# Two-layer conditioned transformer with mixed attention heads and routed experts

A Trainium2 kernel in raw Bass, and a series of changes to it. Each change is traced through the code, then its result is given.

The kernel gives every engine its own instruction stream and orders the streams with counted semaphores. Two layers of attention and the first layer's feed-forward work run first, with weights streamed through seven ring slots. A router then picks two of eight experts per token, and the PE gathers the chosen rows through the matrix `sel`. The expert loop runs four slices of 896 hidden columns per expert in one of four size classes, and several of its semaphores rise by 4 per slice, so their thresholds have the form `4 * J + ...`. Hidden values pass from `hs` through a PE transpose and a Scalar copy into `hsT`, `down` accumulates into `bank[4]` to `bank[7]`, and the Vector engine adds the scattered result into `yacc` and clears these banks for the next expert.

## The inputs

The reference program's inputs, by name, type and shape:

~~~text
x: float32 [1, 256, 1024]
c: float32 [1, 1024]
w_ada: float32 [2, 1024, 6144]
b_ada: float32 [2, 6144]
g_mix: float32 [2, 1024]
w_in: float32 [2, 1024, 3656]
g_heads: float32 [2, 16, 64]
w_out: float32 [2, 1024, 1024]
g_ffn: float32 [2, 1024]
w_ff_gate: float32 [1, 1024, 2816]
w_ff_up: float32 [1, 1024, 2816]
w_ff_down: float32 [1, 2816, 1024]
w_router: float32 [1, 1024, 8]
w_exp_gate: float32 [1, 8, 1024, 3584]
w_exp_up: float32 [1, 8, 1024, 3584]
w_exp_down: float32 [1, 8, 3584, 1024]
g_final: float32 [1024]
~~~

## The kernel

This version passes the check below. Parts that the changes do not touch are left out, as marked.

~~~python
from contextlib import ExitStack
import numpy as np
import concourse.bass as bass
from concourse import mybir
F32 = mybir.dt.float32
I32 = mybir.dt.int32
U32 = mybir.dt.uint32
ALU = mybir.AluOpType
ACT = mybir.ActivationFunctionType
AX_X = mybir.AxisListType.X
P = 128
T = 256
D = 1024
KC = D // P
DEPTH = 2
HD = 64
NH = 4
MIX = 4
QKV = 3 * NH * HD
IH = 8
DSA_K = T // 4
FF = 2816
NE = 8
FE = 3584
EPS = 1e-6
CW = 512
HC = CW // 2
SLOTS = 7
FJ = -(-FF // CW)
ES = 4
EW = FE // ES
EH = EW // 2
ET = EW // P
KP = KC // 2
BIG = 1e30
ARENA = 8800
TAKEN = -3e38
SQ = P + T
ALIBI = 12
C_IDENT, C_ONES, C_TRIU, C_NEGTRI, C_NEGONES, C_SLOT = (i * P for i in range(6))
C_FIRST = 2 * P
C_STICK = C_SLOT + T
C_CAUSAL = C_STICK + SQ
C_IOTA = C_CAUSAL + SQ
C_END = C_IOTA + NE
ADA = 6 * D // CW
GATES = (4, 5, 10, 11)
STICK, SPARSE, DILATED, LOCAL = range(MIX)
SEQ = (STICK, DILATED, LOCAL, SPARSE)
SLOPE_NO = {SPARSE: 0, DILATED: 1, LOCAL: 2}
TOPK_STEPS = DSA_K // 8
# ... lines 52 to 54 left out
    def add(*steps):
        out.extend(steps)
    def proj(*g):
        add(*(("proj", x) for x in g))
    def ada_sum(whole=True):
        i = next(late, None)
        if i is not None:
            add(("sum", i))
            if whole:
                rest()
    def rest():
        add(*[("rest", i) for what, i in out if what == "sum" and ("rest", i) not in out])
    def ada():
        add(*[("ada", i) for what, i in out if what == "sum" and ("ada", i) not in out])
# ... lines 69 to 134 left out
def group_key(l, g):
    if g < 5:
        return ("idxq" if g < 4 else "idxkw", l, 0)
    s, t = divmod(g - 5, 5)
    return ("qk" if t < 4 else "v", l, SEQ[s])
# ... lines 140 to 155 left out
PLANS = [plan(l) for l in range(DEPTH)]
STREAM = stream()
BASE = len(STREAM)
SHIFT = -BASE % SLOTS
PLACE = {key: ((i + SHIFT) % SLOTS, (i + SHIFT) // SLOTS) for i, key in enumerate(STREAM)}
FIRST_USE = {s: min(u for a, u in PLACE.values() if a == s) for s in range(SLOTS)}
ADA_SPLIT = 6
def ada_after(l, at):
    i = STREAM.index(at) + 1
    out = []
    while i < len(STREAM) and STREAM[i][0] == "ada":
        out.append(STREAM[i])
        i += 1
    return out
ADA_ORDER = [k for k in STREAM if k[0] == "ada"]
ADA_NO = {k: n for n, k in enumerate(ADA_ORDER)}
CAPS = (64, 96, 160)
UNITS = {1: [("half", 0)], 2: [("half", 0), ("quarter", 64)], 3: [("wide", 0), ("quarter", 128)],
         4: [("wide", 0), ("wide", 128)]}
ITEMS = {n: sum(2 if kind == "wide" else 1 for kind, _ in units) for n, units in UNITS.items()}
# ... lines 176 to 200 left out
def build(nc, x, c, w_ada, b_ada, g_mix, w_in, g_heads, w_out, g_ffn, w_ff_gate, w_ff_up, w_ff_down,
          w_router, w_exp_gate, w_exp_up, w_exp_down, g_final, ctab_in, btab_in, out):
    with ExitStack() as ctx:
        def sb(name, shape, dt=F32):
            return ctx.enter_context(nc.sbuf_tensor(name, shape, dt))
        def sem(name):
            return ctx.enter_context(nc.semaphore(name))
# ... lines 208 to 226 left out
        def part(n):
            At.at += n
            assert At.at <= ARENA
            return arena[:, At.at - n:At.at]
# ... lines 231 to 239 left out
        relu = zb[:, 0:2]
        neg = eb[:, 0:2]
        ex = eb[:, 2:4]
        pt = zb[:, 0:2]
        sq = zb[:, 2:4].rearrange("p h n -> p (h n)")[:, 0:2 * T].rearrange("p (b n) -> p b n", b=2)
        iw = part(16).rearrange("p (b h) -> p b h", b=2)
        v8 = part(8)
        mn = part(24).rearrange("p (b h) -> p b h", b=2)
        den = part(24).rearrange("p (b h) -> p b h", b=2)
        rden = part(24).rearrange("p (b h) -> p b h", b=2)
        At.at = 0
        ffT = part(2 * 4 * T).rearrange("p (b t n) -> p b t n", b=2, t=4)
        fsg = part(2 * T).rearrange("p (b n) -> p b n", b=2)
        At.at = 0
        ys = part(2 * D).rearrange("p (q n) -> p q n", q=2)
        yacc = part(2 * D).rearrange("p (b n) -> p b n", b=2)
        sel = part(2 * 2 * T).rearrange("p (b n) -> p b n", b=2)
        selg = part(2 * T).rearrange("p (b n) -> p b n", b=2)
        selgT = part(2 * T).rearrange("p (q n) -> p q n", q=2)
        lg = part(2 * NE).rearrange("p (b e) -> p b e", b=2)
        top = part(2 * NE).rearrange("p (b e) -> p b e", b=2)
        topi = sb("topi", [P, 2, 8], U32)
        topf = part(2 * NE).rearrange("p (b e) -> p b e", b=2)
        oh = part(4 * NE).rearrange("p (b k e) -> p b k e", b=2, k=2)
        at = part(4 * NE).rearrange("p (b k e) -> p b k e", b=2, k=2)
        chosen = part(2 * NE).rearrange("p (b e) -> p b e", b=2)
        gt = part(8).rearrange("p (b e) -> p b e", b=2)
        pos = part(2 * (NE + 1)).rearrange("p (b r) -> p b r", b=2)
        gate = part(2 * (NE + 1)).rearrange("p (b r) -> p b r", b=2)
        total = part(NE)
        counts = part(3 * NE)
        first = part(4 * 12).rearrange("p (a r) -> p a r", a=4)
        place = part(2 * 2 * 2).rearrange("p (h b k) -> p h b k", h=2, b=2)
        route = part(2 * (NE + 1)).rearrange("p (a r) -> p a r", a=2)
        wr = arena[:, ARENA - KC * NE:].rearrange("p (c e) -> p c e", c=KC)
        route_i = sb("route_i", [P, 2, NE + 1], I32)
        flat = ring.rearrange("p s n -> p (s n)")
        eg = flat[:, 0:KC * EW].rearrange("p (c n) -> p c n", c=KC)
        eu = flat[:, KC * EW:2 * KC * EW].rearrange("p (c n) -> p c n", c=KC)
        ed = flat[:, 2 * KC * EW:2 * KC * EW + ET * D].rearrange("p (c n) -> p c n", c=ET)
        TAIL = 2 * KC * EW + ET * D
        xall = flat[:, TAIL:TAIL + KC * 3 * T].rearrange("p (c n) -> p c n", c=KC)
        xsT = hT
        moe = bt.rearrange("p a n -> p (a n)")[:, D:]
        sg = moe[:, 0:2 * EH].rearrange("p (b n) -> p b n", b=2)
        hs = moe[:, 2 * EH:4 * EH].rearrange("p (b n) -> p b n", b=2)
        hsT = moe[:, 4 * EH:4 * EH + 2 * EW].rearrange("p (b n) -> p b n", b=2)
        def class_of(eng, r):
            return eng.value_load(route_i[0:1, 1, bass.ds(r, 1)], min_val=1, max_val=4)
        gfin = bt[:, 0:3, :].rearrange("p a n -> p (a n)")[:, 0:D]
        bank = [ctx.enter_context(nc.psum_tensor(f"bank{i}", [P, CW], F32)) for i in range(8)]
        full = [sem(f"full{i}") for i in range(SLOTS)]
        s_const, s_const2 = sem("const_in"), sem("late_const_in")
        s_tab, s_x, s_rows = sem("tables_in"), sem("x_in"), sem("rows_in")
        s_wr, s_gfin, s_out = sem("router_in"), sem("gfinal_in"), sem("out_done")
        setup_t, setup_c = sem("setup_transposed"), sem("setup_copied")
        cond_r = sem("cond_ready")
        acc_r, ada_p, ada_c = sem("ada_sums"), sem("ada_product"), sem("ada_copied")
        ss_r, sq_r, xn_r = sem("square_sums"), sem("root"), sem("xn_ready")
        tr_p, tr_v, tr_a = sem("transposed"), sem("transposed_copied_v"), sem("transposed_copied_a")
        proj_p, proj_c = sem("projected"), sem("projected_copied")
# ... lines 301 to 315 left out
        g_used, u_used, d_used = sem("gate_pieces_used"), sem("up_pieces_used"), sem("down_pieces_used")
        eg_p, eu_p, esg_a, eh_v = sem("expert_gate"), sem("expert_up"), sem("expert_silu"), sem("expert_hidden")
        et_p, et_a, ey_p = sem("expert_hidden_t"), sem("expert_hidden_t_copied"), sem("expert_out")
        selg_v, sgt_p, sgt_v = sem("scatter_weights"), sem("scatter_transposed"), sem("scatter_matrix")
        ys_a, ys_v, sct_p = sem("expert_out_copied_a"), sem("expert_out_copied_v"), sem("scattered")
        yzero_v, yacc_v = sem("banks_cleared"), sem("y_summed")
        dv, fin_a, fin_v = sem("vector_chain"), sem("final_act"), sem("final_ready")
        ident = ct[:, C_IDENT:C_IDENT + P]
        ones = ct[:, C_ONES:C_ONES + P]
        def slot(key, n):
            return ring[:, PLACE[key][0], 0:KC * n].rearrange("p (c n) -> p c n", c=KC)
        def slot_rows(key, nr):
            return ring[:, PLACE[key][0], 0:nr * D].rearrange("p (c n) -> p c n", c=nr)
        def arrived(eng, key):
            s, u = PLACE[key]
            eng.wait_ge(full[s], 16 * (u - FIRST_USE[s] + 1))
        def released(key):
            kind, l, i = key
            turn = SEQ.index(i) if kind in ("qk", "v") else 0
            return {"ada": (ada_p, ADA_NO.get(key, 0) + 1), "idxq": (proj_p, 25 * l + 4), "idxkw": (proj_p, 25 * l + 5),
                    "qk": (proj_p, 25 * l + 9 + 5 * turn), "v": (proj_p, 25 * l + 10 + 5 * turn),
                    "wout": (wo_p, 4 * l + 3 + i), "ffg": (gu_p, min(4 * i + 4, FF // P)),
                    "ffu": (gu_p, min(4 * i + 4, FF // P)), "ffd": (y_p, i + 1 + 3 * (i == FJ - 1))}[kind]
        def released_by(lo, hi):
            return [released(key) for key in STREAM[-SLOTS:] if PLACE[key][0] * KC * CW < hi
                    and (PLACE[key][0] + 1) * KC * CW > lo]
        def done(n, i):
            return i + 1 if i < ITEMS[n] - 1 else 4
        def share(n, i):
            return 1 if i < ITEMS[n] - 1 else 5 - ITEMS[n]
        def before_last(n, i):
            return 1 if i < ITEMS[n] - 2 else 5 - ITEMS[n]
        def norm_no(l, which):
            return 3 * l + which
        def ff_tiles(j):
            return (min(FF, (j + 1) * CW) - j * CW) // P
# ... lines 352 to 375 left out
            def load(key):
                s, u = PLACE[key]
                n = STREAM.index(key)
                if n >= SLOTS:
                    sp.wait_ge(*released(STREAM[n - SLOTS]))
                src, dst = source(key)
                sp.dma_start(dst, src).then_inc(full[s], 16)
# ... lines 383 to 398 left out
            def room(J, lo, hi, used, n):
                if J == 0:
                    for s, n in released_by(lo, hi):
                        sp.wait_ge(s, n)
                else:
                    sp.wait_ge(used, n)
# ... lines 405 to 429 left out
        def _(pe):
# ... lines 431 to 468 left out
            def turned(no):
                pe.wait_ge(tr_v, 4 * (no + 1))
                pe.wait_ge(tr_a, 4 * (no + 1))
            def group(G):
                if G >= 2:
                    pe.wait_ge(proj_c, G - 1)
                return bank[G % 2]
# ... lines 476 to 481 left out
            for l in range(DEPTH):
# ... lines 483 to 509 left out
                def half(h):
                    return slice(HD * (h % 2), HD * (h % 2) + HD)
                def values(s):
                    return vAB[:, s] if s < 2 else vCD[:, s - 2]
                def index_scores(h):
                    if h == 0:
                        pe.wait_ge(proj_c, 25 * l + 5)
                    if h >= 4:
                        pe.wait_ge(is_a, IH * l + h - 3)
                    o = bank[4 + h % 4]
                    mm(o[:, 0:P], iq[half(h), h // 2, 0:P], ik[half(h), 0:P], start=True, stop=True)
                    mm(o[:, P:SQ], iq[half(h), h // 2, P:T], ik[half(h), :], start=True, stop=True).then_inc(is_p, 1)
                def stick_scores(h):
                    pe.wait_ge(is_a, IH * l + 5 + h)
                    pe.wait_ge(proj_c, 25 * l + 9)
                    q, k = qkT[half(h), 0, h // 2, :], qkT[half(h), 0, 2 + h // 2, :]
                    mm(bank[4 + h][:, 0:T], k[:, 0:P], q, start=True, stop=True)
                    mm(bank[4 + h][:, T:SQ], k[:, P:T], q[:, P:T], start=True, stop=True).then_inc(z_p, 1)
# ... lines 528 to 536 left out
                def pv(m, h, wt, o):
                    v = values(m)
                    mm(o[:, h * HD:(h + 1) * HD], wt[:, 0:P], v[:, 0, h * HD:(h + 1) * HD], start=True, stop=True)
                    dst = o[:, T + h * HD:T + (h + 1) * HD]
                    mm(dst, wt[:, P:T], v[:, 0, h * HD:(h + 1) * HD], start=True, stop=False)
                    return mm(dst, wt[:, T:SQ], v[:, 1, h * HD:(h + 1) * HD], start=False, stop=True)
                def out_bank(m):
                    if 4 * l + m:
                        pe.wait_ge(o_v, 4 * l + m)
                def stick_out():
                    pe.wait_ge(proj_c, 25 * l + 10)
                    for h in range(NH):
                        pe.wait_ge(stA_a, NH * l + h + 1)
                        if h == 0:
                            out_bank(0)
                        last = pv(0, h, zb[:, h, :], bank[3])
                    last.then_inc(o_p, 1)
                def score(n):
                    m, h = 1 + n // NH, n % NH
                    N = ALIBI * l + n
# ... lines 557 to 565 left out
                def turn_weights(n):
                    N = ALIBI * l + n
# ... lines 568 to 574 left out
                def apply(n):
                    m, h = 1 + n // NH, n % NH
                    pe.wait_ge(pt_c, ALIBI * l + n + 1)
                    if h == 0:
                        pe.wait_ge(proj_c, 25 * l + 10 + 5 * m)
                        out_bank(m)
                    pv(m, h, pt[:, n % 2, :], bank[3]).then_inc(o_p, 1)
# ... lines 582 to 656 left out
            pe.wait_ge(sel_v, 2)
            for k in range(KC):
                for b in range(2):
                    last = mm(bank[k][:, :], xn[:, b, k * P:(k + 1) * P], sel[:, b, :], start=(b == 0), stop=(b == 1))
                last.then_inc(gat_p, 1)
            def hidden(J, n, i, a, unit, c=0):
                kind, t0 = unit
                w, o, last_item = (eg, eu)[a], bank[a], i == ITEMS[n] - 1
                for k in range(KC):
                    if i == 0 and k % 2 == 0:
                        pe.wait_ge((full_g, full_u)[a][k // 2], 16 * J + 16)
                    if kind == "wide":
                        last = mm(o[:, 0:EH], xsT[:, k, t0:t0 + P], w[:, k, c * EH:(c + 1) * EH],
                                  start=(k == 0), stop=(k == KC - 1))
                    else:
                        for c2 in range(2):
                            last = mm(o[64 * c2:64 * c2 + 64, 0:EH], xsT[:, k, t0:t0 + 64],
                                      w[:, k, c2 * EH:(c2 + 1) * EH], start=(k == 0), stop=(k == KC - 1))
                    if last_item and k % 2:
                        last.then_inc((g_used, u_used)[a], 1)
                    elif (n == 1 and k == KC - 2) or (not last_item and k == KC - 1):
                        last.then_inc((eg_p, eu_p)[a], 3 if n == 1 else before_last(n, i))
            def quarter(t0, ks):
                for k in ks:
                    for q, w in enumerate((eg, eg, eu, eu)):
                        last = mm(bank[2][32 * q:32 * q + 32, 0:EH], xsT[:, k, t0:t0 + 32],
                                  w[:, k, (q % 2) * EH:(q % 2 + 1) * EH], start=(k == 0), stop=(k == KC - 1))
                        if k % 2 and q % 2:
                            last.then_inc(u_used if q == 3 else g_used, 1)
            def turn_hidden(J, n, i, kind, o, c=0):
                if kind != "quarter":
                    pe.wait_ge(eh_v, 4 * J + done(n, i))
                rows_ = slice(64, P) if kind == "quarter" else slice(0, P)
                h, one_ = hs[rows_, i % 2, :], ident[rows_, rows_]
                m = 64 if kind == "quarter" else P
                for t in range(3):
                    nc.tensor.transpose(o[:, t * m:(t + 1) * m], h[:, t * P:(t + 1) * P], one_)
                if kind == "wide":
                    last = mm(o[64 * c:64 * c + 64, 3 * P:4 * P], h[:, 3 * P:EH], ident, start=True, stop=True)
                else:
                    for c2 in range(2):
                        last = mm(o[64 * c2:64 * c2 + 64, 3 * m:3 * m + m // 2], h[:, 3 * P:EH],
                                  one_[:, c2 * m // 2:(c2 + 1) * m // 2], start=True, stop=True)
                last.then_inc(et_p, share(n, i))
            def down(J, n, u, tiles, items):
                kind = UNITS[n][u][0]
                for i in items:
                    pe.wait_ge(et_a, 4 * J + done(n, i))
                for t in tiles:
                    if u == 0 and t % 3 == 0:
                        pe.wait_ge(full_d[t // 3], (32 if t == 6 else 16) * J + (32 if t == 6 else 16))
                    if kind == "wide":
                        for hf in range(2):
                            last = mm(bank[4 + 2 * u + hf][:, :], hsT[:, u, t * P:(t + 1) * P],
                                      ed[:, t, hf * CW:(hf + 1) * CW], start=False, stop=True, skip_group_check=True)
                    else:
                        m, parts = (64, 2) if kind == "half" else (32, 4)
                        at_ = (t % 3) * 2 * m + (t // 3) * m if t < 6 else 6 * m
                        for c in range(parts):
                            last = mm(bank[4 + 2 * u][m * c:m * c + m, 0:D // parts], hsT[:, u, at_:at_ + m],
                                      ed[:, t, c * (D // parts):(c + 1) * (D // parts)], start=False, stop=True,
                                      skip_group_check=True)
                    if u == len(UNITS[n]) - 1 and t in (2, 5, 6):
                        last.then_inc(d_used, 1)
            ALL = range(ET)
            def step(r, J, n):
                A = UNITS[n][0]
                B = UNITS[n][1] if len(UNITS[n]) > 1 else None
                if n == 1:
                    hidden(J, n, 0, 0, A)
                    hidden(J, n, 0, 1, A)
                    turn_hidden(J, n, 0, "half", bank[3])
                    pe.wait_ge(yzero_v, r + 1)
                    down(J, n, 0, ALL, (0,))
                elif n == 2:
                    hidden(J, n, 0, 0, A)
                    hidden(J, n, 0, 1, A)
                    quarter(B[1], range(0, 6))
                    turn_hidden(J, n, 0, "half", bank[3])
                    quarter(B[1], range(6, KC))
                    pe.wait_ge(yzero_v, r + 1)
                    down(J, n, 0, range(0, 4), (0,))
                    pe.wait_ge(eh_v, 4 * J + done(n, 1))
                    down(J, n, 0, range(4, 5), ())
                    turn_hidden(J, n, 1, "quarter", bank[7])
                    down(J, n, 0, range(5, ET), ())
                    down(J, n, 1, ALL, (1,))
                elif n == 3:
                    hidden(J, n, 0, 0, A, 0)
                    hidden(J, n, 0, 1, A, 0)
                    pe.wait_ge(esg_a, 4 * J + done(n, 0))
                    hidden(J, n, 1, 0, A, 1)
                    turn_hidden(J, n, 0, "wide", bank[3], 0)
                    hidden(J, n, 1, 1, A, 1)
                    quarter(B[1], range(0, 6))
                    turn_hidden(J, n, 1, "wide", bank[7], 1)
                    quarter(B[1], range(6, KC))
                    pe.wait_ge(yzero_v, r + 1)
                    down(J, n, 0, range(0, 4), (0, 1))
                    pe.wait_ge(eh_v, 4 * J + done(n, 2))
                    down(J, n, 0, range(4, 5), ())
                    turn_hidden(J, n, 2, "quarter", bank[3])
                    down(J, n, 0, range(5, ET), ())
                    down(J, n, 1, ALL, (2,))
                else:
                    hidden(J, n, 0, 0, A, 0)
                    hidden(J, n, 0, 1, A, 0)
                    pe.wait_ge(esg_a, 4 * J + done(n, 0))
                    hidden(J, n, 1, 0, A, 1)
                    turn_hidden(J, n, 0, "wide", bank[2], 0)
                    hidden(J, n, 1, 1, A, 1)
                    pe.wait_ge(esg_a, 4 * J + done(n, 1))
                    hidden(J, n, 2, 0, B, 0)
                    turn_hidden(J, n, 1, "wide", bank[3], 1)
                    hidden(J, n, 2, 1, B, 0)
                    pe.wait_ge(esg_a, 4 * J + done(n, 2))
                    hidden(J, n, 3, 0, B, 1)
                    pe.wait_ge(et_a, 4 * J + done(n, 0))
                    turn_hidden(J, n, 2, "wide", bank[2], 0)
                    hidden(J, n, 3, 1, B, 1)
                    pe.wait_ge(yzero_v, r + 1)
                    down(J, n, 0, ALL, (0, 1))
                    turn_hidden(J, n, 3, "wide", bank[3], 1)
                    down(J, n, 1, ALL, (2, 3))
            def scatter(r, n):
                tiles = range(2 if n > 2 else 1)
                pe.wait_ge(selg_v, r + 1)
                for q in tiles:
                    for b in range(2):
                        last = nc.tensor.transpose(bank[0][:, q * T + b * P:q * T + (b + 1) * P],
                                                   selg[:, b, q * P:(q + 1) * P], ident)
                last.then_inc(sgt_p, 1)
                pe.wait_ge(ys_v, r + 1)
                pe.wait_ge(ys_a, r + 1)
                for b in range(2):
                    for hf in range(2):
                        for q in tiles:
                            last = mm(bank[4 + 2 * b + hf][:, :], selgT[:, q, b * P:(b + 1) * P],
                                      ys[:, q, hf * CW:(hf + 1) * CW], start=(q == 0), stop=(q == tiles[-1]))
                        last.then_inc(sct_p, 1)
            pe.wait_ge(route_v, 1)
# ... lines 798 to 806 left out
        def _(ve):
            ts, tt, stt = nc.vector.tensor_scalar, nc.vector.tensor_tensor, nc.vector.scalar_tensor_tensor
            ttr = nc.vector.tensor_tensor_reduce
            count = {}
            def signal(ins, s):
                ins.then_inc(s, 1)
                count[s.name] = count.get(s.name, 0) + 1
            def own(s):
                ve.wait_ge(s, count[s.name])
            def then(ins):
                signal(ins, dv)
                own(dv)
            def ada_sum(key, chunks=None):
# ... lines 820 to 822 left out
                for k in chunks or range(end):
                    if k:
                        ins = stt(acc[:, :], w[:, k, :], cond[:, k:k + 1], acc[:, :], ALU.mult, ALU.add)
                    else:
                        ve.wait_ge(cond_r, 1)
                        if n:
                            ve.wait_ge(ada_p, n)
                        arrived(ve, key)
                        ins = ts(acc[:, :], w[:, 0, :], cond[:, 0:1], None, ALU.mult)
                    if k < end - 1:
                        then(ins)
                    else:
                        signal(ins, acc_r)
            def ada_take(key):
# ... lines 837 to 849 left out
                if i // 2 in (1, 4):
                    then(ins)
                    w = i // 2 // 4
                    g0 = 96 + 16 * w + 8 * l + 4 * (i % 2)
                    ins = stt(acol[:, l, w, 4 * (i % 2):4 * (i % 2) + 4], part, 1.0, cols[:, g0:g0 + 4],
                              ALU.add, ALU.mult)
                signal(ins, ada_c)
            taken = [0]
            def ada_take_all(keys):
                while taken[0] <= ADA_NO[keys[-1]]:
                    ada_take(ADA_ORDER[taken[0]])
                    taken[0] += 1
            def ada(keys, wait=True):
                for key in keys:
                    if ADA_NO[key]:
                        ada_take_all([ADA_ORDER[ADA_NO[key] - 1]])
                    ada_sum(key)
                if wait and keys:
                    ada_take_all(keys)
            def norm(no, b):
                ve.wait_ge(sq_r, 2 * no + b + 1)
                then(nc.vector.reciprocal(st[:, 4 + b:5 + b], st[:, 2 + b:3 + b]))
                signal(ts(xn[:, b, :], xs[:, b, :], st[:, 4 + b:5 + b], None, ALU.mult), xn_r)
            def turned(no):
                l, which = no // 3, no % 3
                if which != 1:
                    own(ada_c)
                for k in (0, 1, 4, 5):
# ... lines 878 to 880 left out
                    if which == 1:
                        ins = ts(hT[:, k, :], src, cols[:, 128 + 8 * l + k:129 + 8 * l + k], None, ALU.mult)
                    else:
                        w = which // 2
                        ins = ts(hT[:, k, :], src, acol[:, l, w, k:k + 1],
                                 mcol[:, l, 24 * w + k:24 * w + k + 1], ALU.mult, ALU.add)
                    signal(ins, tr_v)
            def add_to_x(kind, hf, b, n):
                tmp = zb.rearrange("p h n -> p (h n)")[:, (n % 2) * CW:(n % 2 + 1) * CW]
                own(ada_c)
                if count.get(x_v.name, 0) > 1:
                    ve.wait_ge(x_v, count[x_v.name] - 1)
                then(tt(tmp, bank[4 + 2 * hf + b][:, :], gates[:, kind, hf * CW:(hf + 1) * CW], ALU.mult))
                part = xs[:, b, hf * CW:(hf + 1) * CW]
                signal(tt(part, part, tmp, ALU.add), x_v)
# ... lines 896 to 901 left out
            def biased(l, n):
                N = ALIBI * l + n
# ... lines 904 to 915 left out
            def weights_out(l, n):
                ve.wait_ge(pt_p, ALIBI * l + n + 1)
                if n >= 2:
                    ve.wait_ge(o_p, 13 * l + 1 + n - 1)
                signal(nc.vector.tensor_copy(pt[:, n % 2, :], bank[6 + n % 2][:, 0:SQ]), pt_c)
            def head_sums(m, o):
                own(o_v)
                then(tt(sq, o, o, ALU.mult))
                signal(nc.vector.tensor_reduce(st[:, 8:40].rearrange("p (b a) -> p b a", b=2)[:, :, m * NH:(m + 1) * NH],
                                               sq.rearrange("p b (a d) -> p b a d", d=HD), AX_X, ALU.add), hr_v)
# ... lines 926 to 939 left out
            def index_sum(l, h):
                ve.wait_ge(is_a, IH * l + h + 1)
                if h:
                    own(is_v)
                elif l == 0:
                    ve.wait_ge(s_const2, 16)
                before = sc[:, 0, :] if h else ct[:, C_CAUSAL:C_CAUSAL + SQ]
                r = relu[:, h % 2, :]
                stt(sc[:, 0, 0:P], r[:, 0:P], iw[:, 0, h:h + 1], before[:, 0:P], ALU.mult, ALU.add)
                signal(stt(sc[:, 0, P:SQ], r[:, P:SQ], iw[:, 1, h:h + 1], before[:, P:SQ], ALU.mult, ALU.add), is_v)
            def top8(t):
                if t == 0:
# ... lines 952 to 956 left out
                if t == TOPK_STEPS - 1:
                    then(ts(selm, sc[:, 0, :], TAKEN / 2, BIG, ALU.is_gt, ALU.mult))
            for l in range(DEPTH):
                if l == 0:
# ... lines 961 to 963 left out
                for what, n in PLANS[l]:
# ... lines 965 to 978 left out
                    elif what == "sp":
                        own(z_v)
                        ve.wait_ge(ze_a, 3 * l + 3)
                        for h in range(NH):
                            signal(stt(eb[:, h, :], zb[:, h, :], 0.0, eb[:, h, :], ALU.max, ALU.add), sp_r)
                    elif what == "suf":
                        own(sp_r)
# ... lines 986 to 1012 left out
                        if j >= 2:
                            ve.wait_ge(y_p, j - 1)
                        for t in range(ff_tiles(j)):
                            ve.wait_ge(sg_a, n + 1)
                            signal(tt(ffT[:, j % 2, t, :], fsg[:, n % 2, :], bank[n % 2][:, T:2 * T], ALU.mult), h_v)
                            n += 1
                            if t % 2 == 0:
                                ada(ada_after(l, ("ffu", 0, j))[t // 2:t // 2 + 1], wait=False)
                    ada_take_all([("ada", 1, 8)])
                    for n in range(4):
                        ve.wait_ge(y_p, FJ + n)
                        add_to_x(1, n % 2, n // 2, n)
                        if n == 2:
                            norm(2, 0)
                    own(x_v)
            slots = ct[:, C_SLOT:C_SLOT + T]
            ve.wait_ge(r_p, 1)
            signal(nc.vector.memset(first, 0.0), dv)
            then(nc.vector.tensor_copy(lg, bank[0][:, 0:2 * NE].rearrange("p (b e) -> p b e", b=2)))
            for b in range(2):
                then(nc.vector.max(top[:, b, :], lg[:, b, :]))
                then(nc.vector.max_index(topi[:, b, :], top[:, b, :], lg[:, b, :]))
            then(nc.vector.tensor_copy(topf, topi[:, :, :]))
            for b in range(2):
                for k in range(2):
                    then(ts(oh[:, b, k, :], ct[:, C_IOTA:C_IOTA + NE], topf[:, b, k:k + 1], None, ALU.is_equal))
            signal(tt(chosen, oh[:, :, 0, :], oh[:, :, 1, :], ALU.add), sel_v)
            signal(tt(gt[:, :, 0], top[:, :, 1], top[:, :, 0], ALU.subtract), r_v)
            own(sel_v)
            ve.wait_ge(r_p, 2)
            then(nc.vector.tensor_copy(counts, bank[1][:, 0:3 * NE]))
            cum = counts[:, 0:2 * NE].rearrange("p (b e) -> p b e", b=2)
            sums = counts[:, 2 * NE:3 * NE]
            then(nc.vector.tensor_copy(first[:, 0, 5:12], sums[:, 0:NE - 1]))
            for n in range(3):
                then(tt(first[:, n + 1, 4:12], first[:, n, 4:12], first[:, n, 4 - (1 << n):12 - (1 << n)], ALU.add))
            starts = first[:, 3, 4:12]
            then(tt(pos[:, :, 0:NE], cum, starts.unsqueeze(1).to_broadcast([P, 2, NE]), ALU.add))
            then(tt(at, oh, pos[:, :, 0:NE].unsqueeze(2).to_broadcast([P, 2, 2, NE]), ALU.mult))
            then(nc.vector.tensor_reduce(place[:, 0], at, AX_X, ALU.add))
            then(ts(place[:, 1], place[:, 0], -float(T), None, ALU.add))
            for k in range(2):
                for h in range(2):
                    for b in range(2):
                        dst, p_ = sel[:, b, h * T:(h + 1) * T], place[:, h, b, k:k + 1]
                        if k:
                            ins = stt(dst, slots, p_, dst, ALU.is_equal, ALU.add)
                        else:
                            ins = ts(dst, slots, p_, None, ALU.is_equal)
                        if (h, b) != (1, 1) or k == 0:
                            signal(ins, dv)
                if k == 0:
                    own(dv)
            signal(ins, sel_v)
            signal(tt(pos[:, :, 0:NE], cum, chosen, ALU.mult), dv)
            then(ts(total, sums, float(CAPS[0]), 1.0, ALU.is_gt, ALU.add))
            for cap in CAPS[1:]:
                then(stt(total, sums, float(cap), total, ALU.is_gt, ALU.add))
            signal(nc.vector.memset(route, 0.0), dv)
            signal(nc.vector.memset(pos[:, :, NE:NE + 1], 0.0), dv)
            signal(nc.vector.memset(gate[:, :, NE:NE + 1], 0.0), dv)
            own(dv)
            signal(nc.vector.tensor_copy(route[:, 0, 0:NE], starts), dv)
            then(nc.vector.tensor_copy(route[:, 1, 0:NE], total))
            signal(nc.vector.tensor_copy(route_i[:, :, :], route), route_v)
            own(route_v)
            ve.wait_ge(r_a, 1)
            then(ts(gt[:, :, 2], gt[:, :, 1], 1.0, None, ALU.add))
            then(nc.vector.reciprocal(gt[:, :, 2], gt[:, :, 2]))
            then(tt(gt[:, :, 3], gt[:, :, 1], gt[:, :, 2], ALU.mult))
            for b in range(2):
                then(ts(gate[:, b, 0:NE], oh[:, b, 0, :], gt[:, b, 2:3], None, ALU.mult))
                then(stt(gate[:, b, 0:NE], oh[:, b, 1, :], gt[:, b, 3:4], gate[:, b, 0:NE], ALU.mult, ALU.add))
            signal(nc.vector.memset(xall[:, :, 2 * T:], 0.0), dv)
            for k in range(0, KC, 2):
                ve.wait_ge(gat_p, k + 1)
                signal(ts(xall[:, k, 0:2 * T], bank[k][:, :], acol[:, 1, 1, k:k + 1], mcol[:, 1, 24 + k:25 + k],
                          ALU.mult, ALU.add), dv)
            own(dv)
            ve.wait_ge(xall_a, KC // 2)
            def window(r):
                t0 = 0 if isinstance(r, int) else \
                    ve.value_load(route_i[0:1, 0, bass.ds(r, 1)], min_val=0, max_val=2 * T)
                nc.vector.tensor_copy(xsT[:, :, :], xall[:, :, bass.ds(t0, T)]).then_inc(xsT_v, 1)
            def scatter_weights(r):
                for b in range(2):
                    last = ts(selg[:, b, :], slots, pos[:, b, bass.ds(r, 1)], gate[:, b, bass.ds(r, 1)],
                              ALU.is_equal, ALU.mult)
                last.then_inc(selg_v, 1)
            def clear_banks():
                for i in range(4):
                    last = nc.vector.memset(bank[4 + i][:, :], 0.0)
                last.then_inc(yzero_v, 1)
            def up_ready(J, n, i):
                if i == ITEMS[n] - 1:
                    ve.wait_ge(u_used, 4 * J + 4)
                else:
                    ve.wait_ge(eu_p, 3 * J + (i + 1 if i < ITEMS[n] - 2 else 3))
            def step(J, n):
                i = 0
                for kind, _ in UNITS[n]:
                    for c in range(2 if kind == "wide" else 1):
                        ve.wait_ge(esg_a, 4 * J + done(n, i))
                        up_ready(J, n, i)
                        rows_, o = (slice(64, P), bank[2]) if kind == "quarter" else (slice(0, P), bank[1])
                        tt(hs[rows_, i % 2, :], sg[rows_, i % 2, :], o[rows_, 0:EH], ALU.mult).then_inc(eh_v, share(n, i))
                        i += 1
            def expert_end(r, n):
                window(r + 1)
                tiles = 2 if n > 2 else 1
                ve.wait_ge(sgt_p, r + 1)
                last = nc.vector.tensor_copy(selgT[:, 0:tiles, :].rearrange("p q n -> p (q n)"), bank[0][:, 0:tiles * T])
                if n > 1:
                    ve.wait_ge(d_used, 3 * ES * r + 3 * ES)
                if n in (2, 3):
                    s0, q = (64, 0) if n == 2 else (0, 1)
                    for c in range(4):
                        last = nc.vector.tensor_copy(ys[s0:s0 + 32, q, c * T:(c + 1) * T],
                                                     bank[6][32 * c:32 * c + 32, 0:T])
                elif n == 4:
                    for hf in range(2):
                        last = nc.vector.tensor_copy(ys[:, 1, hf * CW:(hf + 1) * CW], bank[6 + hf][:, :])
                last.then_inc(ys_v, 1)
            window(0)
            clear_banks()
            scatter_weights(0)
            signal(nc.vector.memset(ys, 0.0), dv)
            signal(nc.vector.memset(yacc, 0.0), yacc_v)
            with ve.Fori(0, NE) as r:
                which = class_of(ve, r)
                for n in range(1, 5):
                    with ve.If(which == n):
                        with ve.Fori(0, ES) as s:
                            step(r * ES + s, n)
                        expert_end(r, n)
                ve.wait_ge(yacc_v, 4 * r + 1)
                for b in range(2):
                    for hf in range(2):
                        ve.wait_ge(sct_p, 4 * r + 2 * b + hf + 1)
                        y_ = yacc[:, b, hf * CW:(hf + 1) * CW]
                        tt(y_, y_, bank[4 + 2 * b + hf][:, :], ALU.add).then_inc(yacc_v, 1)
                ve.wait_ge(yacc_v, 4 * r + 5)
                clear_banks()
                scatter_weights(r + 1)
            ve.wait_ge(yacc_v, 4 * NE + 1)
            for b in range(2):
                then(tt(yacc[:, b, :], yacc[:, b, :], gates[:, 1, :], ALU.mult))
                signal(tt(xs[:, b, :], xs[:, b, :], yacc[:, b, :], ALU.add), x_v)
            own(x_v)
            ve.wait_ge(s_gfin, 16)
            for b in range(2):
                ve.wait_ge(sq_r, 9 + b)
                then(nc.vector.reciprocal(st[:, 4 + b:5 + b], st[:, 2 + b:3 + b]))
                stt(xn[:, b, :], xs[:, b, :], st[:, 4 + b:5 + b], gfin, ALU.mult, ALU.mult).then_inc(fin_v, 1)
        @block.scalar
        def _(ae):
            act = nc.scalar.activation
            eps, one = epst[:, 0:1], epst[:, 1:2]
            def norm(no, x_ready):
                if no in (2, 4):
                    act(st[:, 5 + no // 2:6 + no // 2], epst[:, 1:2], ACT.Sqrt)
                for b in range(2):
                    x_ready(b)
                    act(xn[:, b, :], xs[:, b, :], ACT.Square, accum_out=st[:, b:b + 1]).then_inc(ss_r, 1)
                    ae.wait_ge(ss_r, 2 * no + b + 1)
                    act(st[:, 2 + b:3 + b], st[:, b:b + 1], ACT.Sqrt, bias=eps, scale=1.0 / D).then_inc(sq_r, 1)
            def turned(no, scales):
                l, which = no // 3, no % 3
                ae.wait_ge(ada_c, ADA_NO[scales] + 1)
                for k in (2, 3, 6, 7):
                    g = k // 2
                    ae.wait_ge(tr_p, 4 * no + g + 1)
# ... lines 1185 to 1192 left out
            def copied(l, g):
                G = 25 * l + g
# ... lines 1195 to 1198 left out
                elif g == 4:
                    act(ik, o[:, 0:T], ACT.Copy)
                    ins = act(iw.rearrange("p b h -> p (b h)"), o[:, T:T + 2 * IH], ACT.Copy,
                              scale=float(HD ** -0.5 * IH ** -0.5))
                else:
                    s, t = divmod(g - 5, 5)
# ... lines 1205 to 1210 left out
            def exps(l, n):
                N = ALIBI * l + n
# ... lines 1213 to 1261 left out
            def silu(J, n, i):
                if i == ITEMS[n] - 1:
                    ae.wait_ge(g_used, 4 * J + 4)
                else:
                    ae.wait_ge(eg_p, 3 * J + (i + 1 if i < ITEMS[n] - 2 else 3))
                if UNITS[n][-1][0] == "quarter" and i == ITEMS[n] - 1:
                    ins = act(sg[64:P, i % 2, :], bank[2][0:64, 0:EH], ACT.Silu)
                else:
                    ins = act(sg[:, i % 2, :], bank[0][:, 0:EH], ACT.Silu)
                ins.then_inc(esg_a, share(n, i))
            def turned_hidden(J, n, i, u, c, o):
                kind = UNITS[n][u][0]
                ae.wait_ge(et_p, 4 * J + done(n, i))
                if kind == "wide":
                    act(hsT[:, u, 3 * c * P:3 * (c + 1) * P], o[:, 0:3 * P], ACT.Copy)
                    ins = act(hsT[64 * c:64 * c + 64, u, 6 * P:7 * P], o[64 * c:64 * c + 64, 3 * P:4 * P], ACT.Copy)
                else:
                    m = 7 * (64 if kind == "half" else 32)
                    ins = act(hsT[:, u, 0:m], o[:, 0:m], ACT.Copy)
                ins.then_inc(et_a, share(n, i))
            def step(J, n):
                if n == 1:
# ... lines 1284 to 1306 left out
            def expert_end(r, n):
                ae.wait_ge(d_used, 3 * ES * r + 3 * ES)
                for hf in range(2):
                    if UNITS[n][0][0] == "half":
                        ins = act(ys[0:64, 0, hf * CW:(hf + 1) * CW], bank[4][64 * hf:64 * hf + 64, :], ACT.Copy)
                    else:
                        ins = act(ys[:, 0, hf * CW:(hf + 1) * CW], bank[4 + hf][:, :], ACT.Copy)
                ins.then_inc(ys_a, 1)
# ... lines 1315 to 1323 left out
def kernel(**inputs):
# ... lines 1325 to 1331 left out
    args = [nc.dram_tensor(n, a.shape, F32, kind="ExternalInput").ap() for n, a in arrays.items()]
    args.append(nc.dram_tensor("out", (1, T, D), F32, kind="ExternalOutput").ap())
# ... lines 1334 to 1337 left out
~~~

## The check

Each version is built for the chip and then run in the instruction-level simulator with its race detector on. The run must end, and the outputs must be finite and agree with the reference within bounds. A version can fail by a data race (a PSUM bank conflict among them), a semaphore race, a deadlock, NaN or inf, wrong values, a read of memory that it has not written, or a refusal by the build. The simulator fills memory that was never written with NaN and refuses most reads of bytes that still belong to an earlier tile.

## Change 1, to the kernel above

This one passes the check and is taken as given; a later change starts from it.

~~~diff
--- before.py
+++ after.py
@@ -700,8 +700,9 @@
                 last.then_inc(et_p, share(n, i))
             def down(J, n, u, tiles, items):
                 kind = UNITS[n][u][0]
-                for i in items:
-                    pe.wait_ge(et_a, 4 * J + done(n, i))
+                if tiles[0] == 0:
+                    for i in items:
+                        pe.wait_ge(et_a, 4 * J + done(n, i))
                 for t in tiles:
                     if u == 0 and t % 3 == 0:
                         pe.wait_ge(full_d[t // 3], (32 if t == 6 else 16) * J + (32 if t == 6 else 16))
~~~

## Change 2, to the kernel above

~~~diff
--- before.py
+++ after.py
@@ -684,8 +684,7 @@
                         if k % 2 and q % 2:
                             last.then_inc(u_used if q == 3 else g_used, 1)
             def turn_hidden(J, n, i, kind, o, c=0):
-                if kind != "quarter":
-                    pe.wait_ge(eh_v, 4 * J + done(n, i))
+                pe.wait_ge(eh_v, 4 * J + done(n, i))
                 rows_ = slice(64, P) if kind == "quarter" else slice(0, P)
                 h, one_ = hs[rows_, i % 2, :], ident[rows_, rows_]
                 m = 64 if kind == "quarter" else P
@@ -735,11 +734,9 @@
                     turn_hidden(J, n, 0, "half", bank[3])
                     quarter(B[1], range(6, KC))
                     pe.wait_ge(yzero_v, r + 1)
-                    down(J, n, 0, range(0, 4), (0,))
-                    pe.wait_ge(eh_v, 4 * J + done(n, 1))
-                    down(J, n, 0, range(4, 5), ())
+                    down(J, n, 0, range(0, 5), (0,))
                     turn_hidden(J, n, 1, "quarter", bank[7])
-                    down(J, n, 0, range(5, ET), ())
+                    down(J, n, 0, range(5, ET), (0,))
                     down(J, n, 1, ALL, (1,))
                 elif n == 3:
                     hidden(J, n, 0, 0, A, 0)
~~~

The change moves the quarter's `eh_v` wait into `turn_hidden`, drops the separate wait in the `n == 2` step, merges tiles 0 to 4 into one `down`, and names item 0 for the later tiles. Two things are to be checked: whether `turn_hidden` reads the quarter's `hs` only after `eh_v` covers its write, and whether tile 4 of `down` has its operands ready without the earlier wait.

For `n == 2` the Vector engine adds `share(2, 0)` = 1 to `eh_v` for item 0 and 5 - 2 = 3 for the quarter, which it writes into `hs[64:P, 1, :]`. `turn_hidden(J, n, 1, "quarter", bank[7])` now starts by waiting for 4J + `done(2, 1)` = 4J + 4, a value that needs the quarter's increment. The transposes stand behind that wait.

The wait can end. The Vector write needs `u_used` at 4J + 4 and the quarter's Silu needs `g_used` at 4J + 4; `quarter` adds 1 to each at k = 1, 3, 5 and 7, all issued earlier. For `n == 3` the separate wait stays and the new one repeats its value, 4J + 4.

Tile 4 reads `hsT[:, 0, 192:256]` and `ed[:, 4, ...]`. Item 0's single activation writes columns 0:448, and the merged call waits for its `et_a` count, 4J + 1. The loop waits for `full_d[1]` at t = 3, and `yzero_v` covers the cleared `bank[4]`. The tile touches no `hs`, so `eh_v` ordered nothing for it. The `(0,)` on tiles 5 and 6 repeats a count already reached.

Verdict: it passes the check.

Result: the version passed the check.

## Change 3, on top of change 1

~~~diff
--- before.py
+++ after.py
@@ -267,7 +267,6 @@
         pos = part(2 * (NE + 1)).rearrange("p (b r) -> p b r", b=2)
         gate = part(2 * (NE + 1)).rearrange("p (b r) -> p b r", b=2)
         total = part(NE)
-        counts = part(3 * NE)
         first = part(4 * 12).rearrange("p (a r) -> p a r", a=4)
         place = part(2 * 2 * 2).rearrange("p (h b k) -> p h b k", h=2, b=2)
         route = part(2 * (NE + 1)).rearrange("p (a r) -> p a r", a=2)
@@ -738,9 +737,9 @@
                     pe.wait_ge(yzero_v, r + 1)
                     down(J, n, 0, range(0, 4), (0,))
                     pe.wait_ge(eh_v, 4 * J + done(n, 1))
-                    down(J, n, 0, range(4, 5), ())
+                    down(J, n, 0, range(4, 5), (0,))
                     turn_hidden(J, n, 1, "quarter", bank[7])
-                    down(J, n, 0, range(5, ET), ())
+                    down(J, n, 0, range(5, ET), (0,))
                     down(J, n, 1, ALL, (1,))
                 elif n == 3:
                     hidden(J, n, 0, 0, A, 0)
@@ -755,9 +754,9 @@
                     pe.wait_ge(yzero_v, r + 1)
                     down(J, n, 0, range(0, 4), (0, 1))
                     pe.wait_ge(eh_v, 4 * J + done(n, 2))
-                    down(J, n, 0, range(4, 5), ())
+                    down(J, n, 0, range(4, 5), (0, 1))
                     turn_hidden(J, n, 2, "quarter", bank[3])
-                    down(J, n, 0, range(5, ET), ())
+                    down(J, n, 0, range(5, ET), (0, 1))
                     down(J, n, 1, ALL, (2,))
                 else:
                     hidden(J, n, 0, 0, A, 0)
@@ -1041,10 +1040,8 @@
             signal(tt(gt[:, :, 0], top[:, :, 1], top[:, :, 0], ALU.subtract), r_v)
             own(sel_v)
             ve.wait_ge(r_p, 2)
-            then(nc.vector.tensor_copy(counts, bank[1][:, 0:3 * NE]))
-            cum = counts[:, 0:2 * NE].rearrange("p (b e) -> p b e", b=2)
-            sums = counts[:, 2 * NE:3 * NE]
-            then(nc.vector.tensor_copy(first[:, 0, 5:12], sums[:, 0:NE - 1]))
+            cum = bank[1][:, 0:2 * NE].rearrange("p (b e) -> p b e", b=2)
+            then(nc.vector.tensor_copy(first[:, 0, 5:12], bank[1][:, 2 * NE:3 * NE - 1]))
             for n in range(3):
                 then(tt(first[:, n + 1, 4:12], first[:, n, 4:12], first[:, n, 4 - (1 << n):12 - (1 << n)], ALU.add))
             starts = first[:, 3, 4:12]
@@ -1066,9 +1063,9 @@
                     own(dv)
             signal(ins, sel_v)
             signal(tt(pos[:, :, 0:NE], cum, chosen, ALU.mult), dv)
-            then(ts(total, sums, float(CAPS[0]), 1.0, ALU.is_gt, ALU.add))
+            then(ts(total, bank[1][:, 2 * NE:3 * NE], float(CAPS[0]), 1.0, ALU.is_gt, ALU.add))
             for cap in CAPS[1:]:
-                then(stt(total, sums, float(cap), total, ALU.is_gt, ALU.add))
+                then(stt(total, bank[1][:, 2 * NE:3 * NE], float(cap), total, ALU.is_gt, ALU.add))
             signal(nc.vector.memset(route, 0.0), dv)
             signal(nc.vector.memset(pos[:, :, NE:NE + 1], 0.0), dv)
             signal(nc.vector.memset(gate[:, :, NE:NE + 1], 0.0), dv)
~~~

The change drops `counts`, reads the router counts directly from `bank[1]`, and names items in the later `down` calls of the `n == 2` and `n == 3` steps. Two things are to be checked: whether `bank[1]` keeps the counts, with no other engine accessing it, until the last read for `total`, and whether every `et_a` wait skipped by `down` was already made in the same step.

The counts lie in `bank[1][:, 0:24]` after `ve.wait_ge(r_p, 2)`. The PE's gather starts after `pe.wait_ge(sel_v, 2)`; its third matmul, k = 1 and b = 0, writes all 512 columns of `bank[1]`. `sel_v` becomes 1 at `chosen` and 2 at the last write of `sel`. The copy into `first` and the sum of `cum` and `starts` precede that signal.

The product of `cum` and `chosen` and the three reads for `total` follow it, and all four now read `bank[1]`. They signal only `dv`, which the gather does not await; `pe.wait_ge(route_v, 1)` comes after the gather. While the two `bank[0]` matmuls run, the Vector engine can pass the exposed product and reach the first `ts` into `total`. Nothing orders that read before the PE's write. The PSUM page of the Trainium skill makes two engines on one bank and quadrant at the same time a collision.

The `et_a` place holds: the calls from tiles 4 and 5 skip 4J + 1, and for `n == 3` also 4J + 2, which `range(0, 4)` awaited in the same step.

Verdict: it fails with a data race.

Result: the version failed with a data race.

~~~text
PsumBankConflict: PSUM bank conflict (core 0): PE WRITE(bank1) and the earlier DVE READ(bank1) both use PSUM bank 1, partitions 0-31, and nothing orders them: the earlier instruction is DVE instruction #630 and engine PE is only synchronized with DVE instructions through #628. Two engines may not access one 2048-byte PSUM bank within the same 32-partition quadrant at the same time, reads included and whether or not their bytes overlap (here partitions 0-127 on DVE and 0-127 on PE): the bank is one single-ported RAM per partition and the hardware does not arbitrate. On trn2 the NEFF runs to completion and NRT reports TRAINIUM_NC_ERROR_TYPE_PSUM_COLLISION (NRT_EXEC_COMPLETED_WITH_ERR, code 1004), a colliding read can return corrupted data and a colliding Activation or DVE write is mostly dropped; measured for every pairing of a PE write, an Activation read or write and a DVE read or write in one block, clean across quadrants and across banks. Order the two with a semaphore wait, or put them on different banks. (neuron-cc's scheduler fences such pairs, in a pass concourse does not run; Tile serializes the accesses to each PSUM bank.)
[cut]
~~~

## Change 4, to the kernel above

This one passes the check and is taken as given; later changes start from it.

~~~diff
--- before.py
+++ after.py
@@ -737,9 +737,9 @@
                     pe.wait_ge(yzero_v, r + 1)
                     down(J, n, 0, range(0, 4), (0,))
                     pe.wait_ge(eh_v, 4 * J + done(n, 1))
-                    down(J, n, 0, range(4, 5), ())
+                    down(J, n, 0, range(4, 5), (0,))
                     turn_hidden(J, n, 1, "quarter", bank[7])
-                    down(J, n, 0, range(5, ET), ())
+                    down(J, n, 0, range(5, ET), (0,))
                     down(J, n, 1, ALL, (1,))
                 elif n == 3:
                     hidden(J, n, 0, 0, A, 0)
@@ -754,9 +754,9 @@
                     pe.wait_ge(yzero_v, r + 1)
                     down(J, n, 0, range(0, 4), (0, 1))
                     pe.wait_ge(eh_v, 4 * J + done(n, 2))
-                    down(J, n, 0, range(4, 5), ())
+                    down(J, n, 0, range(4, 5), (0, 1))
                     turn_hidden(J, n, 2, "quarter", bank[3])
-                    down(J, n, 0, range(5, ET), ())
+                    down(J, n, 0, range(5, ET), (0, 1))
                     down(J, n, 1, ALL, (2,))
                 else:
                     hidden(J, n, 0, 0, A, 0)
~~~

## Change 5, on top of change 4

~~~diff
--- before.py
+++ after.py
@@ -700,8 +700,9 @@
                 last.then_inc(et_p, share(n, i))
             def down(J, n, u, tiles, items):
                 kind = UNITS[n][u][0]
-                for i in items:
-                    pe.wait_ge(et_a, 4 * J + done(n, i))
+                if tiles[0] == 0:
+                    for i in items:
+                        pe.wait_ge(et_a, 4 * J + done(n, i))
                 for t in tiles:
                     if u == 0 and t % 3 == 0:
                         pe.wait_ge(full_d[t // 3], (32 if t == 6 else 16) * J + (32 if t == 6 else 16))
@@ -1151,7 +1152,6 @@
                         ve.wait_ge(sct_p, 4 * r + 2 * b + hf + 1)
                         y_ = yacc[:, b, hf * CW:(hf + 1) * CW]
                         tt(y_, y_, bank[4 + 2 * b + hf][:, :], ALU.add).then_inc(yacc_v, 1)
-                ve.wait_ge(yacc_v, 4 * r + 5)
                 clear_banks()
                 scatter_weights(r + 1)
             ve.wait_ge(yacc_v, 4 * NE + 1)
~~~

The change limits the `et_a` waits of `down` to calls beginning at tile 0 and removes the Vector engine's `yacc_v` wait before `clear_banks`. Two things are to be checked: whether every skipped `et_a` wait was already made in the same step, and whether the memsets of `bank[4]` to `bank[7]` are ordered after the `yacc` additions that read those banks.

The calls that start at tile 4 or 5 now skip their items. For `n == 2` the skipped value is 4J + 1, for `n == 3` it is 4J + 1 and 4J + 2. The call over `range(0, 4)` earlier in the same step starts at 0, names the same items and waits for the same values, so this place holds.

The `memset` of `yacc` brings `yacc_v` to 1, and the additions of round r stand behind `ve.wait_ge(yacc_v, 4 * r + 1)`. Four additions then read `bank[4]` to `bank[7]` in turn, each adding 1. The waits between them are on `sct_p`, which counts PE scatters. The next Vector instruction is the `memset` of `bank[4]`. In round 0 the engine has awaited only count 1; the addition that reads `bank[4]` makes it 2, and the Vector engine does not wait for that before the `memset`. The wait for 4r + 5 in the next round comes after the memsets.

So the write of `bank[4]` has no semaphore after its read, a data race under the check. The VectorE page of the Trainium skill says one intervening instruction removes the same-engine hazard that it measured, a read after a write; here a write follows a read with three instructions between, a case that the page does not cover.

Verdict: it fails with a data race.

Result: the version failed with a data race.

~~~text
RaceCondition: Single-core race (core 0)
WRITE(bank4) without proper synchronization with prior op READ(bank4) which is DVE instruction #667, but this WRITE is only synchronized with DVE instructions through #666.
Prior Instruction I-5165 : DVE TensorTensor wait:S[scattered]>=R[DVE_tmp_5161] out=[dt.float32@arena_set+2048:[[8800, 128], [1, 512]]] in=[dt.float32@arena_set+2048:[[8800, 128], [1, 512]], dt.float32@bank4_set:[[512, 128], [1, 512]]] op=AluOpType.add  update:S[y_summed]++1
Current Instruction I-5178 : DVE Memset out=[dt.float32@bank4_set:[[512, 128], [1, 512]]] mode=Const constant=0 
~~~
